# A change to a kernel

A Trainium2 kernel in raw Bass for eight cores. Each change is traced through the code before it is run; then its result is given, and at the end why.

## The reference

~~~python
import math
import jax, jax.numpy as jnp
from jax import lax
import numpy as np
D_MODEL = 1024
BATCH = 4
SEQ = 4096
DEPTH = 1
MEM_LEN = 256
HEAD_DIM = 64
N_Q_HEADS = 8
N_KV_HEADS = 2
GROUP = N_Q_HEADS // N_KV_HEADS
WINDOW = 128
BLOCK = 128
ATTN_W = N_Q_HEADS * HEAD_DIM
KV_W = N_KV_HEADS * HEAD_DIM
CONV_W = D_MODEL // 2
CONV_K = 31
N_CROSS_HEADS = 4
CROSS_HEAD_DIM = 128
CROSS_W = N_CROSS_HEADS * CROSS_HEAD_DIM
N_BRANCH = 3
RMS_EPS = 1e-6
LN_EPS = 1e-5
NEG_BIG = -1e30
SPLIT_SIZES = [ATTN_W, KV_W, KV_W, ATTN_W, 2 * CONV_W, CONV_W, CROSS_W, CROSS_W, N_BRANCH * D_MODEL]
IN_W = sum(SPLIT_SIZES)
SPLIT_POINTS = [int(v) for v in np.cumsum(SPLIT_SIZES)[:-1]]
ALIBI_SLOPES = np.array([2.0 ** (-8.0 * (i + 1) / N_Q_HEADS) for i in range(N_Q_HEADS)], dtype=np.float32)
kernel_name = "hybrid_swa_conformer_conv_memxattn_gated"
def rmsnorm(x, g):
    xf = x.astype(jnp.float32)
    y = xf * lax.rsqrt(jnp.mean(xf * xf, axis=-1, keepdims=True) + RMS_EPS)
    return (y * g.astype(jnp.float32)).astype(x.dtype)
def layernorm(x, g, b):
    xf = x.astype(jnp.float32)
    mu = jnp.mean(xf, axis=-1, keepdims=True)
    var = jnp.mean(jnp.square(xf - mu), axis=-1, keepdims=True)
    y = (xf - mu) * lax.rsqrt(var + LN_EPS)
    return (y * g.astype(jnp.float32) + b.astype(jnp.float32)).astype(x.dtype)
def _band(t, nb):
    B = t.shape[0]
    pad = jnp.zeros((B, BLOCK) + t.shape[2:], t.dtype)
    tp = jnp.concatenate([pad, t], axis=1).reshape((B, nb + 1, BLOCK) + t.shape[2:])
    return jnp.concatenate([tp[:, :-1], tp[:, 1:]], axis=2)
def sliding_window_attention(q, k, v, pos, sinks):
    B, S = q.shape[0], q.shape[1]
    nb = S // BLOCK
    qb = q.reshape(B, nb, BLOCK, N_KV_HEADS, GROUP, HEAD_DIM)
    kw = _band(k, nb)
    vw = _band(v, nb)
    pad_pos = jnp.broadcast_to(pos[:, :1] - (WINDOW + 1), (B, BLOCK))
    pos_p = jnp.concatenate([pad_pos, pos], axis=1).reshape(B, nb + 1, BLOCK)
    kpos = jnp.concatenate([pos_p[:, :-1], pos_p[:, 1:]], axis=2)
    qpos = pos.reshape(B, nb, BLOCK)
    delta = qpos[:, :, :, None] - kpos[:, :, None, :]
    allowed = (delta >= 0) & (delta < WINDOW)
    scale = 1.0 / math.sqrt(HEAD_DIM)
    s = jnp.einsum('bnqhgd,bnkhd->bnhgqk', qb, kw).astype(jnp.float32) * scale
    slopes = jnp.asarray(ALIBI_SLOPES).reshape(N_KV_HEADS, GROUP)
    s = s - slopes[None, None, :, :, None, None] * delta[:, :, None, None, :, :].astype(jnp.float32)
    s = jnp.where(allowed[:, :, None, None, :, :], s, NEG_BIG)
    sink = jnp.broadcast_to(sinks.astype(jnp.float32).reshape(N_KV_HEADS, GROUP)[None, None, :, :, None, None],
                            s.shape[:-1] + (1,))
    p = jax.nn.softmax(jnp.concatenate([s, sink], axis=-1), axis=-1)[..., :-1]
    o = jnp.einsum('bnhgqk,bnkhd->bnqhgd', p.astype(v.dtype), vw)
    return o.reshape(B, S, ATTN_W)
def conformer_conv(u, b_glu, w_dw, b_dw, ln_g, ln_b):
    u = u + b_glu
    a = u[..., :CONV_W] * jax.nn.sigmoid(u[..., CONV_W:])
    c = lax.conv_general_dilated(a, w_dw, window_strides=(1,), padding=[(CONV_K - 1, 0)],
                                 dimension_numbers=('NWC', 'WIO', 'NWC'),
                                 feature_group_count=CONV_W) + b_dw
    return jax.nn.silu(layernorm(c, ln_g, ln_b))
def memory_cross_attention(qc, mem_n, w_mem_kv):
    B, S = qc.shape[0], qc.shape[1]
    kv = mem_n @ w_mem_kv
    km = kv[..., :CROSS_W].reshape(B, MEM_LEN, N_CROSS_HEADS, CROSS_HEAD_DIM)
    vm = kv[..., CROSS_W:].reshape(B, MEM_LEN, N_CROSS_HEADS, CROSS_HEAD_DIM)
    q = qc.reshape(B, S, N_CROSS_HEADS, CROSS_HEAD_DIM)
    s = jnp.einsum('bshd,bmhd->bhsm', q, km).astype(jnp.float32) / math.sqrt(CROSS_HEAD_DIM)
    p = jax.nn.softmax(s, axis=-1)
    o = jnp.einsum('bhsm,bmhd->bshd', p.astype(vm.dtype), vm)
    return o.reshape(B, S, CROSS_W)
def setup_inputs(seed: int = 0) -> dict:
    key = jax.random.key(seed)
    ks = jax.random.split(key, 20)
    nrm = lambda k, shape, fan_in: jax.random.normal(k, shape, jnp.float32) * (fan_in ** -0.5)
    x = jax.random.normal(ks[0], (BATCH, SEQ, D_MODEL), jnp.float32)
    mem = jax.random.normal(ks[1], (BATCH, MEM_LEN, D_MODEL), jnp.float32)
    offset = jax.random.randint(ks[2], (BATCH, 1), 0, 1024, dtype=jnp.int32)
    positions = offset + jnp.arange(SEQ, dtype=jnp.int32)[None, :]
    return {
        "x": x,
        "mem": mem,
        "positions": positions,
        "norm_g": 1.0 + 0.02 * jax.random.normal(ks[3], (DEPTH, D_MODEL), jnp.float32),
        "w_in": nrm(ks[4], (DEPTH, D_MODEL, IN_W), D_MODEL),
        "attn_sinks": 0.5 * jax.random.normal(ks[5], (DEPTH, N_Q_HEADS), jnp.float32),
        "w_o_attn": nrm(ks[6], (DEPTH, ATTN_W, D_MODEL), ATTN_W),
        "b_glu": 0.02 * jax.random.normal(ks[7], (DEPTH, 2 * CONV_W), jnp.float32),
        "w_dw": nrm(ks[8], (DEPTH, CONV_K, 1, CONV_W), CONV_K),
        "b_dw": 0.02 * jax.random.normal(ks[9], (DEPTH, CONV_W), jnp.float32),
        "ln_g": 1.0 + 0.02 * jax.random.normal(ks[10], (DEPTH, CONV_W), jnp.float32),
        "ln_b": 0.02 * jax.random.normal(ks[11], (DEPTH, CONV_W), jnp.float32),
        "w_pw": nrm(ks[12], (DEPTH, CONV_W, D_MODEL), CONV_W),
        "b_pw": 0.02 * jax.random.normal(ks[13], (DEPTH, D_MODEL), jnp.float32),
        "mem_norm_g": 1.0 + 0.02 * jax.random.normal(ks[14], (DEPTH, D_MODEL), jnp.float32),
        "w_mem_kv": nrm(ks[15], (DEPTH, D_MODEL, 2 * CROSS_W), D_MODEL),
        "w_o_cross": nrm(ks[16], (DEPTH, CROSS_W, D_MODEL), CROSS_W),
        "w_out": nrm(ks[17], (DEPTH, D_MODEL, D_MODEL), D_MODEL),
        "final_norm_g": 1.0 + 0.02 * jax.random.normal(ks[18], (D_MODEL,), jnp.float32),
    }
def reference(x, mem, positions, norm_g, w_in, attn_sinks, w_o_attn, b_glu, w_dw, b_dw,
              ln_g, ln_b, w_pw, b_pw, mem_norm_g, w_mem_kv, w_o_cross, w_out, final_norm_g):
    B, S = x.shape[0], x.shape[1]
    for l in range(DEPTH):
        h = rmsnorm(x, norm_g[l])
        proj = h @ w_in[l]
        (q, k, v, g_attn, u_conv, g_conv, q_cross, g_cross, merge) = jnp.split(proj, SPLIT_POINTS, axis=-1)
        a = sliding_window_attention(q.reshape(B, S, N_Q_HEADS, HEAD_DIM),
                                     k.reshape(B, S, N_KV_HEADS, HEAD_DIM),
                                     v.reshape(B, S, N_KV_HEADS, HEAD_DIM),
                                     positions, attn_sinks[l])
        y_attn = (a * jax.nn.silu(g_attn)) @ w_o_attn[l]
        c = conformer_conv(u_conv, b_glu[l], w_dw[l], b_dw[l], ln_g[l], ln_b[l])
        y_conv = (c * jax.nn.silu(g_conv)) @ w_pw[l] + b_pw[l]
        mem_n = rmsnorm(mem, mem_norm_g[l])
        m = memory_cross_attention(q_cross, mem_n, w_mem_kv[l])
        y_cross = (m * jax.nn.silu(g_cross)) @ w_o_cross[l]
        gates = jax.nn.sigmoid(merge).reshape(B, S, N_BRANCH, D_MODEL)
        merged = gates[:, :, 0] * y_attn + gates[:, :, 1] * y_conv + gates[:, :, 2] * y_cross
        x = x + merged @ w_out[l]
    return rmsnorm(x, final_norm_g)
~~~

## The kernel

This version passes the check below. Parts that the changes do not touch are left out, as marked.

~~~python
import contextlib
import math
import numpy as np
import concourse.bass as bass
import concourse.mybir as mybir
from concourse.bass_utils import run_bass_kernel_spmd
DT = mybir.dt
ALU = mybir.AluOpType
AF = mybir.ActivationFunctionType
F32 = DT.float32
BF = DT.bfloat16
I32 = DT.int32
ESZ = {DT.float32: 4, DT.bfloat16: 2, DT.int32: 4}
D_MODEL = 1024
# ... lines 15 to 17 left out
NTOK = 2048
HALO = 128
NT = NTOK + HALO
KC = 8
CONV_K = 31
CH = CONV_K - 1
RMS_EPS = 1e-6
# ... lines 25 to 27 left out
TG = 512
NTG = NTOK // TG
C_GX = 0
C_GM = 8
# ... lines 32 to 37 left out
C_HV = C_SINK + 4
C_WR = C_HV + 4
NCONST = C_WR + 128
# ... lines 41 to 55 left out
class _Op:
    __slots__ = ("idx", "eng", "emit", "deps", "signal", "sigval", "sem", "inc")
    def __init__(self, idx, eng, emit):
        self.idx = idx
        self.eng = eng
# ... lines 61 to 66 left out
class Prog:
# ... lines 68 to 88 left out
        for lo, hi in _ap_runs(ap):
# ... lines 90 to 93 left out
    def add(self, eng, emit, reads=(), writes=(), dsem=None, final=False):
        idx = len(self.ops)
        op = _Op(idx, eng, emit)
        if dsem is not None:
# ... lines 98 to 128 left out
        for d in deps:
            p = self.ops[d]
            if p.sem is not None:
# ... lines 132 to 141 left out
        if final:
            self.final_waits.append(idx)
        return idx
    def emit_all(self):
        nc = self.nc
        counts = {}
        for op in self.ops:
            if op.signal:
                s = op.sem if op.sem is not None else op.eng
# ... lines 151 to 153 left out
        with contextlib.ExitStack() as st:
            sems = {n: st.enter_context(nc.semaphore("s_" + n)) for n in sem_names}
# ... lines 156 to 158 left out
            def run(engname, e):
                seen = {}
                for op in ops:
# ... lines 162 to 164 left out
                    for d in op.deps:
                        p = ops[d]
                        s = p.sem if p.sem is not None else p.eng
# ... lines 168 to 175 left out
                    if op.signal:
                        s = op.sem if op.sem is not None else op.eng
# ... lines 178 to 186 left out
            def _(e):
                run("pe", e)
            @block.scalar
            def _(e):
                run("act", e)
            @block.vector
            def _(e):
                run("dve", e)
            @block.gpsimd
            def _(e):
                run("pool", e)
            @block.sync
            def _(e):
                run("sp", e)
class Arena:
    def __init__(self, nc, nbytes):
        self.t = nc.alloc_sbuf_tensor("arena", [128, nbytes // 4], F32)
        self.nbytes = nbytes
        self.cur = 0
        self.limit = nbytes
    def view(self, off, shape, dtype):
        es = ESZ[dtype]
        n = 1
        for s in shape:
            n *= s
        nb = n * es
        assert off % 4 == 0 and nb % 4 == 0, (off, nb)
        assert off + nb <= self.nbytes, (off, nb, self.nbytes)
        ap = self.t[:, off // 4:(off + nb) // 4]
        if dtype != F32:
            ap = ap.bitcast(dtype)
        if len(shape) == 2:
            ap = ap.rearrange("p (a b) -> p a b", a=shape[0])
        elif len(shape) == 3:
            ap = ap.rearrange("p (a b c) -> p a b c", a=shape[0], b=shape[1])
        return ap
    def alloc(self, shape, dtype):
        es = ESZ[dtype]
        n = 1
        for s in shape:
            n *= s
        nb = (n * es + 63) // 64 * 64
        off = self.cur
        assert off + nb <= self.limit, ("arena overflow", off, nb, self.limit)
        self.cur += nb
        return self.view(off, shape, dtype)
def build_program():
    nc = bass.Bass("TRN2", target_bir_lowering=False)
    def din(name, shape, dtype=F32):
        return nc.dram_tensor(name, list(shape), dtype, kind="ExternalInput").ap()
    xT_d = din("xT", [KC, 128, NT])
    xtok_d = din("xtok", [NTOK, D_MODEL])
    memT_d = din("memT", [KC, 128, 256])
    consts_d = din("consts", [128, NCONST])
# ... lines 241 to 247 stand in the diff
    out_d = nc.dram_tensor("out", [NTOK, D_MODEL], F32, kind="ExternalOutput").ap()
    A = Arena(nc, ARENA)
    psum = nc.alloc_psum_tensor("psum", [128, 4096], F32)
    def bank(b, lo=0, hi=512):
        return psum[:, b * 512 + lo:b * 512 + hi]
    P = Prog(nc)
    hTh = A.alloc([KC, HALO], BF)
    hT_off = A.cur
    hT = [A.alloc([KC, TG], BF) for _ in range(NTG)]
    gA_off = A.cur
# ... lines 258 to 262 left out
    consts = A.alloc([NCONST], F32)
    fg = A.alloc([D_MODEL], F32)
    ident = A.alloc([128], BF)
    ones_bf = A.alloc([128], BF)
    onesm_bf = A.alloc([128], BF)
    ones_f = A.alloc([128], F32)
    esink = A.alloc([4], F32)
    E32 = A.alloc([32], BF)
    hb2 = A.alloc([4], F32)
    kmT = A.alloc([4, 256], BF)
    vm = A.alloc([2, 512], BF)
    nhvB = A.alloc([2], F32)
    epsT = A.alloc([2], F32)
    mhalf = A.alloc([4], F32)
# ... lines 277 to 282 stand in the diff
        return A.view(R0 + off, shape, dtype)
    mw = [view(s * SLAB, [KC, 512], BF) for s in range(5)]
    tm = [None, view(40960, [TG], F32), view(43008, [TG], F32)]
    merged_a = view(46592, [KC, TG], BF)
    sg = [view(54784 + s * 2048, [TG], F32) for s in range(3)]
    tm[0] = view(54784 + 6144, [TG], F32)
    mw.append(view(62976, [KC, 512], BF))
    wout = [view(62976 + SLAB + s * SLAB, [KC, 512], BF) for s in range(2)]
    junk = view(87552, [D_MODEL], BF)
    wo3 = [view(89600 + s * SLAB, [4, 1024], BF) for s in range(3)]
# ... lines 293 to 299 stand in the diff
    XS = 75264
    CP = 32
    RW = 544
    Rt = view(0, [4, 4, RW], BF)
    ytmp = [view(17408 + s * 2048, [TG], F32) for s in range(2)]
    stmp = [view(21504 + s * 1024, [TG], BF) for s in range(2)]
    cfp = view(23552, [4, TG], F32)
    cbf = view(31744, [4, TG], BF)
    csq = view(35840, [4, TG], BF)
    m2 = view(39936, [TG], F32)
    var = view(41984, [TG], F32)
    rsl = view(44032, [TG], F32)
    w_ul = view(XS, [KC, 512], BF)
    w_ug = view(XS + SLAB, [KC, 512], BF)
    w_gc = view(XS + 2 * SLAB, [KC, 512], BF)
    aT = view(XS + 3 * SLAB, [4, CP + NTOK], BF)
    wmem_sb = A.view(gC_off, [KC, 1024], BF)
    sig = [A.view(gC_off + 12288 + s * 2048, [TG], F32) for s in range(2)]
    Lw = A.view(gX_off, [128, 32], BF)
    memT = A.view(gX_off + 8192, [KC, 256], F32)
    sgc = [A.view(gX_off + 8192 + s * 4096, [4, TG], BF) for s in range(2)]
    def region(lo, hi):
        A.cur = lo
        A.limit = hi
    def ccol(c, n=1):
        return consts[:, c:c + n]
    def mm(out, lhsT, rhs, start, stop, tile_position=None):
        if tile_position is None:
            P.add("pe", lambda e: e.matmul(out, lhsT=lhsT, rhs=rhs, start=start, stop=stop),
                  reads=[lhsT, rhs], writes=[out])
        else:
            P.add("pe", lambda e: e.matmul(out, lhsT=lhsT, rhs=rhs, start=start, stop=stop, tile_position=tile_position),
                  reads=[lhsT, rhs], writes=[out])
    def act(out, in_, func, bias=None, scale=None, accum_out=None, extra_reads=()):
# ... lines 334 to 348 left out
    def tt(eng, out, in0, in1, op):
        P.add(eng, lambda e: e.tensor_tensor(out=out, in0=in0, in1=in1, op=op), reads=[in0, in1], writes=[out])
    def ts(eng, out, in0, s1, op0, s2=None, op1=None):
        rd = [in0]
        if not isinstance(s1, float):
            rd.append(s1)
        if s2 is not None and not isinstance(s2, float):
            rd.append(s2)
        if op1 is None:
            P.add(eng, lambda e: e.tensor_scalar(out=out, in0=in0, scalar1=s1, scalar2=None, op0=op0), reads=rd, writes=[out])
        else:
            P.add(eng, lambda e: e.tensor_scalar(out=out, in0=in0, scalar1=s1, scalar2=s2, op0=op0, op1=op1), reads=rd, writes=[out])
    def stt(eng, out, in0, scalar, in1, op0, op1):
        rd = [in0, in1]
        if not isinstance(scalar, float):
            rd.append(scalar)
        P.add(eng, lambda e: e.scalar_tensor_tensor(out=out, in0=in0, scalar=scalar, in1=in1, op0=op0, op1=op1),
              reads=rd, writes=[out])
    def copy(eng, out, in_):
        P.add(eng, lambda e: e.tensor_copy(out=out, in_=in_), reads=[in_], writes=[out])
    def memset(eng, out, val):
        P.add(eng, lambda e: e.memset(out, val), writes=[out])
    def dma(eng, out, in_, sem, final=False, after=()):
        P.add(eng, lambda e: e.dma_start(out=out, in_=in_), reads=[in_] + list(after), writes=[out], dsem=sem, final=final)
    def inproj(ps, wsl, unit, src):
        for kc in range(KC):
            mm(ps, wsl[:, kc, unit * 128:(unit + 1) * 128], src[:, kc, :], kc == 0, kc == KC - 1)
    pjn = [0]
    pj = [[6, 7]]
    def next_pj():
        b = pj[0][pjn[0] % len(pj[0])]
        pjn[0] += 1
# ... lines 381 to 388 stand in the diff
    vtok = A.alloc([17, 128], BF)
    expT = [[A.alloc([512], BF) for _ in range(2)] for _ in range(2)]
    bias_prev = A.alloc([2, 512], BF)
    bias_cur = A.alloc([2, 512], BF)
    bias_halo = A.alloc([2, 512], BF)
# ... lines 394 to 416 stand in the diff
    memset("pool", ones_f, 1.0)
    memset("pool", epsT[:, 0:1], RMS_EPS)
    memset("pool", epsT[:, 1:2], LN_EPS)
    memset("pool", mhalf, -0.5)
    memset("pool", ones_bf, 1.0)
    memset("pool", onesm_bf, 1.0 / 512.0)
    P.add("pool", lambda e: e.affine_select(out=ident, in_=ones_bf, pattern=[[-1, 128]], compare_op=ALU.is_equal,
                                             fill=0.0, base=0, channel_multiplier=1), reads=[ones_bf], writes=[ident])
# ... lines 425 to 457 stand in the diff
        ts("dve", m1, d, 0.0, ALU.is_lt, BIG, ALU.mult)
        tt("dve", dm, m1, d, ALU.add)
        ts("dve", m2, d, 128.0, ALU.is_ge, BIG, ALU.mult)
        tt("dve", dm, dm, m2, ALU.add)
        if halo:
            ts("dve", dm, dm, nhvB[:, 0:1], ALU.add)
        for g in range(2):
            for j in range(4):
                ts("dve", dst[:, g, j * 128:(j + 1) * 128], dm, -8.0 * SLOPES[4 * g + j], ALU.mult)
    def u_k(tg):
        b = next_pj()
        inproj(bank(b), w_kv[:, :, 0:128], 0, hT[tg])
        copy("dve", kT[:, HALO + tg * TG:HALO + (tg + 1) * TG], bank(b))
    def u_v(tg):
        b = next_pj()
        for ti in range(4):
            for kc in range(KC):
                mm(bank(b, ti * 128, (ti + 1) * 128), hT[tg][:, kc, ti * 128:(ti + 1) * 128], w_kv[:, kc, 128:256],
                   kc == 0, kc == KC - 1)
        copy("dve", vtok[:, 1 + tg * 4:5 + tg * 4, :], bank(b).rearrange("p (a b) -> p a b", a=4))
    def u_halo():
        b = next_pj()
        inproj(bank(b, 0, 128), w_kv[:, :, 0:128], 0, hTh)
        for kc in range(KC):
            mm(bank(b, 128, 256), hTh[:, kc, :], w_kv[:, kc, 128:256], kc == 0, kc == KC - 1)
        copy("dve", kT[:, 0:HALO], bank(b, 0, 128))
# ... lines 484 to 494 stand in the diff
        q = qT[tg % 2]
        for kcb in range(2):
            bsrc = bias_cur if kcb == 1 else (bias_halo if B == 0 else bias_prev)
            for g in range(2):
                mm(bank(2 * kcb + g), ident, bsrc[:, g, :], True, False)
        for kcb in range(2):
            kcol = B * 128 + kcb * 128
            for g in range(2):
                mm(bank(2 * kcb + g).rearrange("p (a b) -> p a b", a=4), kT[g * 64:(g + 1) * 64, kcol:kcol + 128],
                   q[g * 64:(g + 1) * 64, :, bl * 128:(bl + 1) * 128], False, True, tile_position=(64 * g, 0))
# ... lines 505 to 507 left out
    def attend(B):
        tg, bl = B // 4, B % 4
        for kcb in range(2):
            for g in range(2):
                mm(bank(5)[g * 64:(g + 1) * 64, :], ones_bf[:, 0:64], expT[g][kcb], kcb == 0, kcb == 1,
                   tile_position=(0, 64 * g))
        for kcb in range(2):
            for g in range(2):
                mm(bank(4)[g * 64:(g + 1) * 64, :], vtok[:, B + kcb, g * 64:(g + 1) * 64], expT[g][kcb],
                   kcb == 0, kcb == 1, tile_position=(0, 64 * g))
        tt("dve", lsum, bank(5), esB, ALU.add)
        act(lsum, lsum, AF.Ln)
        act(lsum, lsum, AF.Exp, scale=-1.0)
        s3 = sgT[tg % 2][:, :, bl * 128:(bl + 1) * 128]
# ... lines 522 to 536 stand in the diff
            mm(bank(b, 0, 256), wmem_sb[:, kc, hd * 128:(hd + 1) * 128], memn[:, kc, :], kc == 0, kc == KC - 1)
        copy("dve", kmT[:, hd, :], bank(b, 0, 256))
    def mem_v(mc):
        b = next_pj()
        for kc in range(KC):
            mm(bank(b), memn[:, kc, mc * 128:(mc + 1) * 128], wmem_sb[:, kc, 512:1024], kc == 0, kc == KC - 1)
        copy("dve", vm[:, mc, :], bank(b))
    def glu_halo():
        for c in range(4):
            b = next_pj()
            for kc in range(KC):
                mm(bank(b, 0, CH), w_ug[:, kc, c * 128:(c + 1) * 128], hTh[:, kc, HALO - CH:HALO], kc == 0, kc == KC - 1)
            for kc in range(KC):
                mm(bank(b, 128, 128 + CH), w_ul[:, kc, c * 128:(c + 1) * 128], hTh[:, kc, HALO - CH:HALO], kc == 0, kc == KC - 1)
            s_ = sig[c % 2]
            act(s_[:, 0:CH], bank(b, 0, CH), AF.Tanh, bias=hb2[:, c:c + 1], scale=0.5)
            ts("dve", s_[:, 0:CH], s_[:, 0:CH], 1.0, ALU.add, 0.5, ALU.mult)
            stt("dve", ytmp[0][:, 0:CH], bank(b, 128, 128 + CH), ccol(C_BGLU + c), s_[:, 0:CH], ALU.add, ALU.mult)
            ts("dve", aT[:, c, CP - CH:CP], ytmp[0][:, 0:CH], ccol(C_HV), ALU.mult)
    def glu(tg, c):
        b = next_pj()
        inproj(bank(b), w_ug, c, hT[tg])
        s_ = sig[c % 2]
        act(s_, bank(b), AF.Tanh, bias=hb2[:, c:c + 1], scale=0.5)
        ts("dve", s_, s_, 1.0, ALU.add, 0.5, ALU.mult)
        b2 = next_pj()
        inproj(bank(b2), w_ul, c, hT[tg])
        stt("dve", aT[:, c, CP + tg * TG:CP + (tg + 1) * TG], bank(b2), ccol(C_BGLU + c), s_, ALU.add, ALU.mult)
    def relayout(tg, cp):
        s0 = CP - CH + tg * TG
        for m in range(4):
            for r in range(4):
                L_ = 540 if r < 3 else 539
                dma("sp", Rt[r * 32:(r + 1) * 32, 2 * cp:2 * cp + 2, m, 0:L_],
                    aT[m * 32:(m + 1) * 32, 2 * cp:2 * cp + 2, s0 + r:s0 + r + L_], "R%d_%d_%d" % (cp, m, r))
    def u_gc(tg, c):
        b = next_pj()
# ... lines 574 to 580 stand in the diff
                   jj == 0, jj == 7, tile_position=(0, 32 * m))
        act(csq[:, c, :], bank(cb), AF.Square, bias=ccol(C_BDW + c))
        act(cbf[:, c, :], bank(cb), AF.Identity, bias=ccol(C_BDW + c))
        ts("dve", cfp[:, c, :], bank(cb), ccol(C_BDW + c), ALU.add)
    def ln_stats():
        for c in range(4):
            mm(bank(2), onesm_bf, cbf[:, c, :], c == 0, c == 3)
        for c in range(4):
            mm(bank(3), onesm_bf, csq[:, c, :], c == 0, c == 3)
# ... lines 590 to 592 left out
        act(var, var, AF.Ln, bias=epsT[:, 1:2])
        act(rsl, var, AF.Exp, scale=-0.5)
    def ln_chunk(tg, c):
        y = ytmp[c % 2]
        s2 = stmp[c % 2]
        tt("dve", y, cfp[:, c, :], bank(2), ALU.subtract)
        tt("dve", y, y, rsl, ALU.mult)
        act(s2, y, AF.Silu, bias=ccol(C_LNB + c), scale=ccol(C_LNG + c))
        tt("dve", gC[tg][:, c, :], s2, sgc[tg % 2][:, c, :], ALU.mult)
    inv_sqrt_d = 1.0 / math.sqrt(128.0)
    def u_qc(tg, hd):
        b = next_pj()
        inproj(bank(b), w_qc, hd, hT[tg])
        copy("dve", qcT[tg % 2][:, hd, :], bank(b))
# ... lines 607 to 613 stand in the diff
            mm(bank(mc), kmT[:, hd, mc * 128:(mc + 1) * 128], qcT[tg % 2][:, hd, :], True, True)
            act(ex[hd % 2][mc], bank(mc), AF.Exp, scale=inv_sqrt_d)
    def x_attend(H):
        tg, hd = H // 4, H % 4
        ob, smb = (4, 5) if H % 2 == 0 else (2, 3)
        for mc in range(2):
# ... lines 620 to 638 stand in the diff
            stt("dve", tm[i], bank(by), ccol(C_BPW + c), s_, ALU.add, ALU.mult)
        else:
            tt("dve", tm[i], bank(by), s_, ALU.mult)
        if i == 1:
            tt("pool", tm[0], tm[0], tm[1], ALU.add)
        if i == 2:
            tt("dve", merged[tg][:, c, :], tm[0], tm[2], ALU.add)
    def zview(kind, tg, half=0):
# ... lines 647 to 650 left out
    zbuf = [zview("a", 0), zview("c", 0), zview("x", 0), zview("a", 0),
# ... lines 652 to 656 left out
    def out_a(t, zb):
        tg, ti = t // 4, t % 4
        for nh in range(2):
            for kc in range(KC):
                mm(bank(zb + nh), merged[tg][:, kc, ti * 128:(ti + 1) * 128], wout[nh][:, kc, :], kc == 0, kc == KC - 1)
        z = zbuf[t]
        tt("dve", z, psum[:, zb * 512:(zb + 2) * 512], z, ALU.add)
        act(junk, z, AF.Square, accum_out=ssq[:, t:t + 1])
        ts("pool", msq[:, t:t + 1], ssq[:, t:t + 1], 1.0 / D_MODEL, ALU.mult, RMS_EPS, ALU.add)
        tt("pool", rsf[:, t:t + 1], msq[:, t:t + 1], mhalf[:, 0:1], ALU.pow)
    def out_b(t):
# ... lines 668 to 673 stand in the diff
    build_bias(bias_cur, 128, 258, False)
# ... lines 675 to 817 stand in the diff
        if t >= 0:
            out_b(t)
    done_b = 0
    k = 0
    while nxt[0] < len(order):
        tg, c, i = order[nxt[0]]
        if c == 0 and i == 0 and tg > 0:
            for t in range(0, 3) if tg == 1 else range(4 * (tg - 1), 4 * tg):
                xtok_load(t)
        merge_item(k % 3, 3 + k % 3)
# ... lines 828 to 830 left out
        if tg > 0 and i == 0 and c % 2 == 0 and c > 0:
            out_b(4 * (tg - 1) + c // 2 - 1)
            if tg == 1 and c == 2:
                xtok_load(3)
        if tg > 1 and i == 0 and c == 0:
            out_b(4 * (tg - 1) - 1)
    for t in range(12, 16):
        xtok_load(t)
    out_b(11)
    out_a(12, 6)
    out_a(13, 0)
# ... lines 842 to 850 stand in the diff
    n = w.shape[1]
    return np.ascontiguousarray(w.reshape(kc, 128, n).transpose(1, 0, 2))
def _prep_inputs(x, mem, positions, norm_g, w_in, attn_sinks, w_o_attn, b_glu, w_dw, b_dw, ln_g, ln_b,
                 w_pw, b_pw, mem_norm_g, w_mem_kv, w_o_cross, w_out, final_norm_g):
    f32 = np.float32
    x = np.asarray(x, f32)
    mem = np.asarray(mem, f32)
    positions = np.asarray(positions, np.int32)
# ... lines 859 to 867 stand in the diff
    cols.append(2816 + np.arange(512))
    cols.append(3328 + np.arange(512))
    mg = []
    for c in range(8):
        for i in range(3):
            mg.append(3840 + i * 1024 + c * 128 + np.arange(128))
    mg = np.concatenate(mg)
    for s in range(6):
        cols.append(mg[s * 512:(s + 1) * 512])
    win = np.stack([_kmajor(W[:, cc], KC) for cc in cols], axis=0)
    wo3 = np.stack([_kmajor(np.asarray(w, f32)[0], 4) for w in (np.asarray(w_o_attn)[:, heads], w_pw, w_o_cross)], axis=0)
    wout = _kmajor(np.asarray(w_out, f32)[0], KC)
    wmem = _kmajor(np.asarray(w_mem_kv, f32)[0], KC)
# ... lines 881 to 887 left out
    for cg in range(16):
# ... lines 889 to 901 left out
    fg = np.repeat(np.asarray(final_norm_g, f32)[None, :], 128, axis=0)
    in_maps = []
    for core in range(NCORES):
# ... lines 905 to 907 left out
        if st > 0:
            xh = x[b, st - HALO:st]
            ph = positions[b, st - HALO:st]
            hv = 1.0
        else:
            xh = np.zeros((HALO, D_MODEL), f32)
            ph = np.zeros((HALO,), np.int32)
            hv = 0.0
        xcat = np.concatenate([xh, xo], axis=0)
        xT = np.ascontiguousarray(xcat.T).reshape(KC, 128, NT)
        memT = np.ascontiguousarray(mem[b].T).reshape(KC, 128, 256)
        cst = cbase.copy()
        cst[:, C_HV] = hv
        pos = np.zeros((128, NPOS), np.int32)
        pos[:, 0:128] = positions[b, st:st + 128][None, :]
        pos[:, 128:256] = positions[b, st + 128:st + 256][None, :]
        pos[:, 256] = ph
# ... lines 925 to 931 stand in the diff
    in_maps = _prep_inputs(**inputs)
    if "nc" not in _CACHE:
        _CACHE["nc"] = build_program()
    nc = _CACHE["nc"]
    res = run_bass_kernel_spmd(nc, in_maps, core_ids=list(range(NCORES)))
    out = np.empty((BATCH, SEQ, D_MODEL), np.float32)
    for core in range(NCORES):
# ... lines 939 to 942 left out
~~~

## The check

Each version is built for the chip and then run in the instruction-level simulator with its race detector on. The run must end, and the outputs must be finite and agree with the reference within bounds. A version can fail by a data race, a semaphore race, a deadlock, NaN or inf, wrong values, a read of memory that it has not written, or a refusal by the build. The simulator fills memory that was never written with NaN and refuses most reads of bytes that still belong to an earlier tile.

## Change 1, to the kernel above

~~~diff
--- before.py
+++ after.py
@@ -241,7 +241,8 @@
     fg_d = din("fg", [128, D_MODEL])
     pos_d = din("pos", [128, NPOS], I32)
     wkv_d = din("wkv", [128, KC, 256])
-    win_d = din("win", [13, 128, KC, 512])
+    wqg_d = din("wqg", [4, 128, KC, 256])
+    win_d = din("win", [11, 128, KC, 512])
     wo3_d = din("wo3", [3, 128, 4, 1024])
     wout_d = din("wout", [128, KC, 1024])
     wmem_d = din("wmem", [128, KC, 1024])
@@ -277,6 +278,7 @@
     ssq = A.alloc([16], F32)
     msq = A.alloc([16], F32)
     rsf = A.alloc([16], F32)
+    ssh = A.alloc([2], F32)
     R0 = A.cur
     SLAB = 8192
     def view(off, shape, dtype):
@@ -293,7 +295,8 @@
     w_qc = view(46592, [KC, 512], BF)
     w_gx = view(54784, [KC, 512], BF)
     qcT = [view(62976, [4, TG], BF), view(71168, [4, TG], BF)]
-    sgx = [view(67072, [4, TG], BF), view(75264, [4, TG], BF)]
+    xgx = view(67072, [4, TG], BF)
+    egx = view(75264, [4, TG], BF)
     ex = [[view(79360 + (2 * a + m) * 1024, [TG], BF) for m in range(2)] for a in range(2)]
     lx = view(83456, [TG], F32)
     tx = view(85504, [TG], F32)
@@ -381,8 +384,8 @@
         return b
     region(R0, A.nbytes)
     w_kv = A.alloc([KC, 256], BF)
-    w_q = A.alloc([KC, 512], BF)
-    w_ga = A.alloc([KC, 512], BF)
+    w_q = [A.alloc([KC, 256], BF) for _ in range(2)]
+    w_ga = [A.alloc([KC, 256], BF) for _ in range(2)]
     qT = [A.alloc([4, TG], BF) for _ in range(2)]
     sgT = [A.alloc([4, TG], BF) for _ in range(2)]
     kT = A.alloc([NT], BF)
@@ -394,23 +397,23 @@
     esB = A.alloc([512], F32)
     lsum = A.alloc([512], F32)
     tmul = A.alloc([512], F32)
-    sq = [A.alloc([640], BF) for _ in range(2)]
-    rstd = [A.alloc([640], F32), A.alloc([512], F32)]
+    rstd = [A.alloc([512], F32) for _ in range(2)]
+    rstdh = A.alloc([HALO], F32)
     memn = A.alloc([KC, 256], BF)
-    sqm = [A.alloc([256], BF) for _ in range(2)]
     rm = A.alloc([256], F32)
-    assert A.cur == R0 + XS, (A.cur - R0, XS)
-    xs = [A.alloc([KC, 640], F32), A.alloc([KC, 512], F32)]
-    A.cur = R0 + XS + 20480
+    assert A.cur <= R0 + XS, (A.cur - R0, XS)
+    A.cur = R0 + XS
+    xs = [A.alloc([KC, 512], F32) for _ in range(2)]
+    xh = A.alloc([KC, HALO], F32)
+    A.cur = R0 + XS + 16384
     posi = A.alloc([NPOS], I32)
     posf = A.alloc([NPOS], F32)
     dtmp = [A.alloc([128], F32) for _ in range(4)]
     dma("sp", consts, consts_d, "consts")
-    blocks = [(0, 640), (640, 1152), (1152, 1664), (1664, 2176)]
     def xload(bi, after=()):
-        c0, c1 = blocks[bi]
+        c0 = HALO + bi * TG
         for kc in range(KC):
-            dma("sp", xs[bi % 2][:, kc, 0:c1 - c0], xT_d[kc, :, c0:c1], "xs%d_%d" % (bi % 2, kc),
+            dma("sp", xs[bi % 2][:, kc, :], xT_d[kc, :, c0:c0 + TG], "xs%d_%d" % (bi % 2, kc),
                 after=after if kc == 0 else ())
     dma("sp", posi, pos_d, "pos")
     xload(0)
@@ -425,33 +428,33 @@
     tt("pool", E32, ident[:, 0:32], ident[:, 32:64], ALU.add)
     tt("pool", E32, E32, ident[:, 64:96], ALU.add)
     tt("pool", E32, E32, ident[:, 96:128], ALU.add)
-    dma("pool", w_kv, wkv_d, "w_kv", after=[xs[0][:, 3, :]])
-    dma("pool", w_q, win_d[0], "w_q", after=[xs[0][:, 7, :]])
-    dma("pool", w_ga, win_d[1], "w_ga", after=[w_q])
+    dma("pool", w_kv, wkv_d, "w_kv", after=[xs[0][:, 5, :]])
+    dma("pool", w_q[0], wqg_d[0], "w_q0")
+    dma("pool", w_q[1], wqg_d[1], "w_q1")
+    dma("pool", w_ga[0], wqg_d[2], "w_ga0")
+    dma("pool", w_ga[1], wqg_d[3], "w_ga1")
+    for kc in range(KC):
+        dma("sp", xh[:, kc, :], xT_d[kc, :, 0:HALO], "xh%d" % kc, after=[w_kv] if kc == 0 else ())
     ts("dve", hb2, ccol(C_BGLU + 4, 4), 0.5, ALU.mult)
     act(esink, ccol(C_SINK, 4), AF.Exp)
-    def rms_stats(bi, sq_eng, pieces):
-        c0, c1 = blocks[bi]
-        w = c1 - c0
-        sl = bi % 2
+    def squares(eng, dst, src):
         for kc in range(KC):
-            if sq_eng == "act":
-                act(sq[kc % 2][:, 0:w], xs[sl][:, kc, 0:w], AF.Square)
+            if eng == "act":
+                act(dst[:, kc, :], src[:, kc, :], AF.Square)
             else:
-                tt(sq_eng, sq[kc % 2][:, 0:w], xs[sl][:, kc, 0:w], xs[sl][:, kc, 0:w], ALU.mult)
-            for b, lo, hi in pieces:
-                mm(bank(b, 0, hi - lo), ones_bf, sq[kc % 2][:, lo:hi], kc == 0, kc == KC - 1)
-        for b, lo, hi in pieces:
-            act(rstd[sl][:, lo:hi], bank(b, 0, hi - lo), AF.Ln, bias=epsT[:, 0:1], scale=1.0 / D_MODEL)
-        act(rstd[sl][:, 0:w], rstd[sl][:, 0:w], AF.Exp, scale=-0.5)
+                tt(eng, dst[:, kc, :], src[:, kc, :], src[:, kc, :], ALU.mult)
+    def stats(ps, src, out):
+        for kc in range(KC):
+            mm(ps, ones_bf, src[:, kc, :], kc == 0, kc == KC - 1)
+        act(out, ps, AF.Ln, bias=epsT[:, 0:1], scale=1.0 / D_MODEL)
+        act(out, out, AF.Exp, scale=-0.5)
+    def normed(dst, src, col, rs, kcs=range(KC)):
+        for kc in kcs:
+            stt("dve", dst[:, kc, :], src[:, kc, :], ccol(col + kc), rs, ALU.mult, ALU.mult)
+    def rms_stats(bi):
+        stats(bank(next_pj()), hT[bi], rstd[bi % 2])
     def rms_apply(bi, kcs):
-        sl = bi % 2
-        h0 = HALO if bi == 0 else 0
-        for kc in kcs:
-            stt("dve", hT[bi][:, kc, :], xs[sl][:, kc, h0:h0 + TG], ccol(C_GX + kc), rstd[sl][:, h0:h0 + TG], ALU.mult, ALU.mult)
-    def rms_apply_halo():
-        for kc in range(KC):
-            stt("dve", hTh[:, kc, :], xs[0][:, kc, 0:HALO], ccol(C_GX + kc), rstd[0][:, 0:HALO], ALU.mult, ALU.mult)
+        normed(hT[bi], xs[bi % 2], C_GX, rstd[bi % 2], kcs)
     def build_bias(dst, qcols, kcol, halo):
         d, m1, dm, m2 = dtmp
         ts("dve", d, posf[:, qcols:qcols + 128], posf[:, kcol:kcol + 1], ALU.subtract)
@@ -484,11 +487,10 @@
         copy("dve", vtok[:, 0, :], bank(b, 128, 256))
     def u_q(tg, c):
         b = next_pj()
-        inproj(bank(b), w_q, c, hT[tg])
+        inproj(bank(b), w_q[c // 2], c % 2, hT[tg])
         copy("dve", qT[tg % 2][:, c, :], bank(b))
-    def u_ga(tg, c):
-        b = next_pj()
-        inproj(bank(b), w_ga, c, hT[tg])
+    def u_ga(tg, c, b):
+        inproj(bank(b), w_ga[c // 2], c % 2, hT[tg])
         act(sgT[tg % 2][:, c, :], bank(b), AF.Silu)
     def scores(B):
         tg, bl = B // 4, B % 4
@@ -522,15 +524,10 @@
         v3 = lambda a: a.rearrange("p (a b) -> p a b", a=4)
         tt("dve", v3(tmul), v3(lsum), s3, ALU.mult)
         tt("dve", gA[tg][:, :, bl * 128:(bl + 1) * 128], v3(bank(4)), v3(tmul), ALU.mult)
-    def mem_stats():
-        b = next_pj()
-        for kc in range(KC):
-            tt("pool", sqm[kc % 2], memT[:, kc, :], memT[:, kc, :], ALU.mult)
-            mm(bank(b, 0, 256), ones_bf, sqm[kc % 2], kc == 0, kc == KC - 1)
-        act(rm, bank(b, 0, 256), AF.Ln, bias=epsT[:, 0:1], scale=1.0 / D_MODEL)
-        act(rm, rm, AF.Exp, scale=-0.5)
-        for kc in range(KC):
-            stt("dve", memn[:, kc, :], memT[:, kc, :], ccol(C_GM + kc), rm, ALU.mult, ALU.mult)
+    def mem_norm():
+        b = next_pj()
+        stats(bank(b, 0, 256), memn, rm)
+        normed(memn, memT, C_GM, rm)
     def mem_k(hd):
         b = next_pj()
         for kc in range(KC):
@@ -574,7 +571,7 @@
         inproj(bank(b), w_gc, c, hT[tg])
         act(sgc[tg % 2][:, c, :], bank(b), AF.Silu)
     def conv(c):
-        cb = c % 2
+        cb = (0, 1, 4, 0)[c]
         for jj in range(8):
             for m in range(4):
                 mm(bank(cb)[m * 32:(m + 1) * 32, :], Lw[:, (4 * c + m) * 8 + jj, :], Rt[:, c, m, 4 * jj:4 * jj + TG],
@@ -607,7 +604,8 @@
     def u_gx(tg, hd):
         b = next_pj()
         inproj(bank(b), w_gx, hd, hT[tg])
-        act(sgx[tg % 2][:, hd, :], bank(b), AF.Silu)
+        copy("dve", xgx[:, hd, :], bank(b))
+        act(egx[:, hd, :], bank(b), AF.Exp, scale=-1.0)
     def x_scores(H):
         tg, hd = H // 4, H % 4
         for mc in range(2):
@@ -620,19 +618,25 @@
             mm(bank(smb), ones_bf, ex[hd % 2][mc], mc == 0, mc == 1)
         for mc in range(2):
             mm(bank(ob), vm[:, mc, hd * 128:(hd + 1) * 128], ex[hd % 2][mc], mc == 0, mc == 1)
-        act(lx, bank(smb), AF.Ln)
+        stt("dve", lx, egx[:, hd, :], 1.0, bank(smb), ALU.add, ALU.mult)
+        act(lx, lx, AF.Ln)
         act(lx, lx, AF.Exp, scale=-1.0)
-        tt("dve", tx, lx, sgx[tg % 2][:, hd, :], ALU.mult)
+        tt("dve", tx, lx, xgx[:, hd, :], ALU.mult)
         tt("dve", gX[tg][:, hd, :], bank(ob), tx, ALU.mult)
     gsrc = [gA, gC, gX]
     merged = [merged_a, A.view(hT_off, [KC, TG], BF), merged_a, A.view(hT_off, [KC, TG], BF)]
     sgn = [0]
-    def item(tg, c, i, bg, by):
+    def item(tg, c, i, bg, by, by_exp=False):
         u = 3 * c + i
         inproj(bank(bg), mw[u // 4], u % 4, hT[tg])
         s_ = sg[sgn[0] % 3]
         sgn[0] += 1
-        act(s_, bank(bg), AF.Sigmoid)
+        if by_exp:
+            act(s_, bank(bg), AF.Exp, scale=-1.0)
+            act(s_, s_, AF.Ln, bias=ones_f[:, 0:1])
+            act(s_, s_, AF.Exp, scale=-1.0)
+        else:
+            act(s_, bank(bg), AF.Sigmoid)
         for k4 in range(4):
             mm(bank(by), wo3[i][:, k4, c * 128:(c + 1) * 128], gsrc[i][tg][:, k4, :], k4 == 0, k4 == 3)
         if i == 1:
@@ -668,6 +672,22 @@
         z = zbuf[t]
         stt("dve", z, z, rsf[:, t:t + 1], fg, ALU.mult, ALU.mult)
         dma("pool", out_d[t * 128:(t + 1) * 128, :], z, "out%d" % t, final=True)
+    def out_last(t, zb):
+        tg, ti = t // 4, t % 4
+        z = zbuf[t]
+        for nh in range(2):
+            for kc in range(KC):
+                mm(bank(zb + nh), merged[tg][:, kc, ti * 128:(ti + 1) * 128], wout[nh][:, kc, :], kc == 0, kc == KC - 1)
+            zh = z[:, nh * 512:(nh + 1) * 512]
+            tt("dve", zh, bank(zb + nh), zh, ALU.add)
+            act(junk[:, 0:512], zh, AF.Square, accum_out=ssh[:, nh:nh + 1])
+        tt("pool", ssq[:, t:t + 1], ssh[:, 0:1], ssh[:, 1:2], ALU.add)
+        ts("pool", msq[:, t:t + 1], ssq[:, t:t + 1], 1.0 / D_MODEL, ALU.mult, RMS_EPS, ALU.add)
+        tt("pool", rsf[:, t:t + 1], msq[:, t:t + 1], mhalf[:, 0:1], ALU.pow)
+        for nh in range(2):
+            zh = z[:, nh * 512:(nh + 1) * 512]
+            stt("dve", zh, zh, rsf[:, t:t + 1], fg[:, nh * 512:(nh + 1) * 512], ALU.mult, ALU.mult)
+            dma(("sp", "pool")[nh], out_d[t * 128:(t + 1) * 128, nh * 512:(nh + 1) * 512], zh, "out%d_%d" % (t, nh), final=True)
     copy("dve", posf, posi)
     ts("dve", nhvB[:, 0:1], ccol(C_HV), -BIG, ALU.mult, BIG, ALU.add)
     build_bias(bias_prev, 128, 257, False)
@@ -675,143 +695,139 @@
     build_bias(bias_halo, 0, 256, True)
     for c in range(4):
         ts("dve", esB[:, c * 128:(c + 1) * 128], ones_f, esink[:, c:c + 1], ALU.mult)
-    rms_stats(0, "act", [(0, 0, 128), (1, 128, 640)])
+    pj[0] = [0, 1, 2, 3, 4, 5, 6, 7]
+    squares("act", hT[0], xs[0])
+    rms_stats(0)
     rms_apply(0, range(KC))
     u_k(0)
     u_v(0)
-    rms_apply_halo()
+    for c in range(4):
+        u_q(0, c)
+    squares("act", hTh, xh)
+    stats(bank(next_pj(), 0, HALO), hTh, rstdh)
+    normed(hTh, xh, C_GX, rstdh)
+    for c in range(4):
+        u_ga(0, c, next_pj())
     u_halo()
-    xload(1, after=[w_ga])
-    xload(2)
+    xload(1, after=[w_q[1]])
+    xload(2, after=[w_ga[1]])
     for kc in range(KC):
         dma("sp", memT[:, kc, :], memT_d[kc], "memT%d" % kc)
-    for c in range(4):
-        u_q(0, c)
-    tt("pool", Lw, E32.unsqueeze(1).to_broadcast([128, 128, 32]),
-       consts[:, C_WR:C_WR + 128].unsqueeze(2).to_broadcast([128, 128, 32]), ALU.mult)
-    for c in range(4):
-        u_ga(0, c)
-    def pj_stats(bi, eng):
-        rms_stats(bi, eng, [(next_pj(), 0, 512)])
-    def slot(B):
-        tg, bl = B // 4, B % 4
-        n = tg + 1
-        if B == 0:
-            pj_stats(1, "pool")
-            rms_apply(1, range(KC))
-            xload(3)
-        elif B == 1:
-            u_k(1)
-            u_v(1)
-            u_q(1, 0)
-            u_q(1, 1)
-            dma("pool", wmem_sb[:, :, 0:512], wmem_d[:, :, 0:512], "wmemA")
-            dma("pool", wmem_sb[:, :, 512:1024], wmem_d[:, :, 512:1024], "wmemB")
-        elif B == 2:
-            u_q(1, 2)
-            u_q(1, 3)
-            pj_stats(2, "pool")
-            rms_apply(2, range(0, 2))
-        elif tg < 3 and bl == 0:
-            u_k(n)
-            u_v(n)
-            u_q(n, 0)
-            if tg == 1:
-                mem_stats()
-        elif tg < 3 and bl == 1:
-            for c in range(1, 4):
-                u_q(n, c)
-            if tg == 1:
-                pj_stats(3, "pool")
-                rms_apply(3, range(0, 2))
-        elif tg < 3 and bl == (3 if tg == 0 else 2):
-            if n + 1 < NTG:
-                rms_apply(n + 1, range(2, 8))
-            for c in range(4):
-                u_ga(n, c)
-        elif B == 7:
-            for hd in range(4):
-                mem_k(hd)
-            dma("pool", w_ug, win_d[3], "w1")
-            dma("pool", w_ul, win_d[2], "w2")
-            dma("pool", w_gc, win_d[4], "w0")
-        elif B == 11:
-            for mc in range(2):
-                mem_v(mc)
-            memset("pool", Rt[:, :, :, RW - 8:RW], 0.0)
-            memset("pool", aT[:, :, 0:CP - CH], 0.0)
-        elif B == 12:
-            glu_halo()
-            glu(0, 0)
-        elif B == 13:
-            glu(0, 1)
-            relayout(0, 0)
-            u_gc(0, 0)
-        elif B == 14:
-            glu(0, 2)
-            u_gc(0, 1)
-        elif B == 15:
-            glu(0, 3)
-            relayout(0, 1)
-            u_gc(0, 2)
-            u_gc(0, 3)
+    squares("pool", hT[1], xs[1])
+    pj[0] = [6, 7]
+    def lw_part(k):
+        for cg in range(8 * k, 8 * k + 8):
+            tt("pool", Lw[:, cg * 8:(cg + 1) * 8, :], E32.unsqueeze(1).to_broadcast([128, 8, 32]),
+               consts[:, C_WR + cg * 8:C_WR + (cg + 1) * 8].unsqueeze(2).to_broadcast([128, 8, 32]), ALU.mult)
+    def load_mem():
+        dma("pool", wmem_sb[:, :, 0:512], wmem_d[:, :, 0:512], "wmemA")
+        dma("pool", wmem_sb[:, :, 512:1024], wmem_d[:, :, 512:1024], "wmemB")
+    def load_conv():
+        dma("pool", w_ug, win_d[1], "w1")
+        dma("pool", w_ul, win_d[0], "w2")
+        dma("pool", w_gc, win_d[2], "w0")
+    def clear_pads():
+        memset("pool", Rt[:, :, :, RW - 8:RW], 0.0)
+        memset("pool", aT[:, :, 0:CP - CH], 0.0)
+    fill = {
+        1: [lambda: rms_stats(1), lambda: squares("pool", hT[2], xs[0])],
+        2: [lambda: u_k(1), lambda: u_v(1)],
+        3: [lambda: u_q(1, 0), lambda: u_q(1, 1), lambda: u_q(1, 2), lambda: u_q(1, 3), lambda: rms_stats(2)],
+        4: [lambda: u_k(2), lambda: u_q(2, 0)],
+        5: [lambda: u_v(2), lambda: u_q(2, 1)],
+        6: [lambda: u_q(2, 2), lambda: rms_stats(3)],
+        7: [lambda: u_q(2, 3), lambda: mem_norm()],
+        8: [lambda: u_k(3), lambda: u_q(3, 0)],
+        9: [lambda: u_v(3), lambda: u_q(3, 1)],
+        10: [lambda: u_q(3, 2)],
+        11: [lambda: u_q(3, 3)],
+        12: [lambda: mem_k(0), lambda: mem_k(1)],
+        13: [lambda: mem_k(2), lambda: mem_k(3)],
+        14: [lambda: mem_v(0)],
+        15: [lambda: mem_v(1)],
+    }
+    post = {
+        1: [lambda: rms_apply(1, range(8)), lambda: xload(3)],
+        3: [lambda: rms_apply(2, range(0, 8)), lambda: squares("pool", hT[3], xs[1]), load_mem],
+        4: [lambda: squares("pool", memn, memT)],
+        6: [lambda: rms_apply(3, range(0, 4)), lambda: lw_part(0)],
+        7: [lambda: rms_apply(3, range(4, 8)), load_conv],
+        9: [lambda: lw_part(1)],
+        11: [clear_pads],
+    }
     for B in range(4 * NTG):
         scores(B)
-        slot(B)
+        for f in fill.get(B, ()):
+            f()
         attend(B)
-    pj[0] = [4, 5, 6, 7]
-    dma("pool", w_qc, win_d[5], "w3")
-    dma("pool", w_gx, win_d[6], "w4")
+        for f in post.get(B, ()):
+            f()
+        if B % 4 == 3 and B < 12:
+            for c in range(4):
+                u_ga(B // 4 + 1, c, (2, 3, 6, 7)[c])
+    pj[0] = [6, 7, 0, 1, 2, 3]
+    dma("pool", w_qc, win_d[3], "w3")
+    dma("pool", w_gx, win_d[4], "w4")
+    glu_halo()
+    glu(0, 0)
+    glu(0, 1)
+    relayout(0, 0)
+    glu(0, 2)
+    glu(0, 3)
+    relayout(0, 1)
+    for c in range(4):
+        u_gc(0, c)
+    pj[0] = [5, 6, 7]
     for tg in range(NTG):
         nx = tg + 1
-        if nx < NTG:
-            fill = [[lambda: glu(nx, 0)], [lambda: glu(nx, 1), lambda: relayout(nx, 0)], [lambda: glu(nx, 2)],
-                    [lambda: glu(nx, 3), lambda: relayout(nx, 1)]]
-            late = [lambda c=c: u_gc(nx, c) for c in range(4)]
-        else:
-            fill = [[lambda: u_qc(0, 0), lambda: u_qc(0, 1)], [lambda: u_qc(0, 2)], [lambda: u_qc(0, 3)], []]
-            late = [lambda c=c: u_gx(0, c) for c in range(4)]
         for c in range(4):
             conv(c)
-            for f in fill[c]:
-                f()
+            if nx < NTG:
+                glu(nx, c)
+                if c % 2 == 1:
+                    relayout(nx, c // 2)
+            elif c < 2:
+                u_qc(0, 2 * c)
+                u_qc(0, 2 * c + 1)
+            else:
+                u_gx(0, 2 * c - 4)
+                u_gx(0, 2 * c - 3)
         ln_stats()
         ln_head()
         for c in range(4):
-            late[c]()
+            if nx < NTG:
+                u_gc(nx, c)
+            else:
+                u_qc(1, c)
             ln_chunk(tg, c)
     pj[0] = [6, 7]
     for s in range(2):
-        dma("pool", mw[s], win_d[7 + s], "mw%d" % s)
+        dma("pool", mw[s], win_d[5 + s], "mw%d" % s)
     dma("pool", wo3[0], wo3_d[0], "wo3_0")
     dma("pool", wo3[1], wo3_d[1], "wo3_1")
     dma("pool", wo3[2], wo3_d[2], "wo3_2")
     for s in range(2, 5):
-        dma("pool", mw[s], win_d[7 + s], "mw%d" % s)
+        dma("pool", mw[s], win_d[5 + s], "mw%d" % s)
     dma("sp", fg, fg_d, "fg")
     order = [(tg, c, i) for tg in range(NTG) for c in range(KC) for i in range(3)]
     nxt = [0]
-    def merge_item(bg, by):
-        item(*order[nxt[0]], bg, by)
+    def merge_item(bg, by, by_exp=False):
+        item(*order[nxt[0]], bg, by, by_exp)
         nxt[0] += 1
-    pending = None
     for H in range(4 * NTG):
         tg, hd = H // 4, H % 4
         x_scores(H)
-        if pending is not None:
-            x_attend(pending)
-        pending = H
-        if tg + 1 < NTG:
-            for k in ((0, 1), (2,), (3,), ())[hd]:
-                u_qc(tg + 1, k)
-            if hd == 3:
-                for k in range(4):
-                    u_gx(tg + 1, k)
-        else:
+        if H > 0:
+            x_attend(H - 1)
+            if (H - 1) // 4 + 1 < NTG:
+                u_gx((H - 1) // 4 + 1, (H - 1) % 4)
+        if tg + 2 < NTG:
+            u_qc(tg + 2, hd)
+        elif tg == NTG - 1:
             for k in range((2, 1, 1, 2)[hd]):
-                merge_item(6, 7)
-    x_attend(pending)
-    dma("pool", mw[5], win_d[12], "mw5")
+                merge_item(6, 7, True)
+    x_attend(4 * NTG - 1)
+    dma("pool", mw[5], win_d[10], "mw5")
     for s in range(2):
         dma("pool", wout[s], wout_d[:, :, s * 512:(s + 1) * 512], "wout%d" % s)
     def pend(t):
@@ -842,9 +858,8 @@
     out_b(12)
     out_a(14, 2)
     out_b(13)
-    out_a(15, 4)
     out_b(14)
-    out_b(15)
+    out_last(15, 4)
     P.emit_all()
     return nc
 def _kmajor(w, kc):
@@ -859,9 +874,8 @@
     W = np.asarray(w_in, f32)[0]
     heads = np.concatenate([np.concatenate([c * 64 + np.arange(64), (4 + c) * 64 + np.arange(64)]) for c in range(4)])
     wkv = _kmajor(W[:, 512:768], KC)
+    wqg = np.stack([_kmajor(W[:, o + heads[h * 256:(h + 1) * 256]], KC) for o in (0, 768) for h in range(2)], axis=0)
     cols = []
-    cols.append(heads)
-    cols.append(768 + heads)
     cols.append(1280 + np.arange(512))
     cols.append(1792 + np.arange(512))
     cols.append(2304 + np.arange(512))
@@ -925,7 +939,7 @@
         pos[:, 257] = positions[b, st:st + 128]
         pos[:, 258] = positions[b, st + 128:st + 256]
         in_maps.append({"xT": xT, "xtok": np.ascontiguousarray(xo), "memT": memT, "consts": cst, "pos": pos,
-                        "fg": fg, "wkv": wkv, "win": win, "wo3": wo3, "wout": wout, "wmem": wmem})
+                        "fg": fg, "wkv": wkv, "wqg": wqg, "win": win, "wo3": wo3, "wout": wout, "wmem": wmem})
     return in_maps
 _CACHE = {}
 def kernel(**inputs):
~~~

### Trace

1. Hunks in order.
 - DRAM: new `wqg_d` [4,128,8,256]; `win_d` shrinks from 13 to 11.
 - `ssh` adds 64 bytes before `R0`.
 - `sgx` pair becomes `xgx` and `egx`.
 - `w_q` and `w_ga` become two halves each.
 - Stats buffers `sq` and `sqm` go; `xh` and `rstdh` appear.
 - Input DMAs are reordered. `squares`, `stats` and `normed` replace the old stats, with squares stored in the destination (`hT`, `hTh`, `memn`).
 - `u_ga` takes a bank; conv banks become (0,1,4,0).
 - The cross gate uses Exp with one Ln. `item` gains `by_exp`. `out_last` handles token tile 15 in halves.
 - The attention schedule becomes the `fill` and `post` tables. GLU work moves after the loop; `u_qc` and `u_gx` are rescheduled. Host packing follows.

2. Host packing. `for o in (0, 768) for h in range(2)` gives q half 0, q half 1, gate half 0, gate half 1. `inproj(bank(b), w_q[c // 2], c % 2, hT[tg])` at c=3 takes half 1, columns 128..255, which is head group 3. `cols` now holds five blocks plus six merge slabs, 11 in all. `win_d[0]` is 1280 (`w_ul`), `win_d[1]` is 1792 (`w_ug`), `win_d[5 + s]` starts the merge slabs and `win_d[10]` is the sixth. The indices agree.

3. Attention layout relative to `R0`. Each [8,256] bf16 is 4096 bytes: `w_kv` 0..4096, `w_q[0]` ..8192, `w_q[1]` ..12288, `w_ga[0]` 12288..16384, `w_ga[1]` 16384..20480. At XS, `xs[0]` and `xs[1]` take 32768 bytes and `xh` ends at XS+36864, below the end of `aT` at XS+41216. `posi`, `posf` and `dtmp` alias `xs[1]`; `build_bias` and `copy("dve", posf, posi)` precede `xload(1)` in code. ARENA is left out, so the 64-byte growth cannot be totalled.

4. Are the squares destroyed before use? `squares("act", hT[0], xs[0])`, then `rms_stats(0)` reads `hT[0]`, then `rms_apply` overwrites it. Block 1: squares before the loop, stats in fill 1, apply in post 1, `u_k(1)` in fill 2. Block 2: squares in fill 1, stats in fill 3, apply in post 3, `u_k(2)` in fill 4. Block 3: `xload(3)` in post 1, squares in post 3, stats in fill 6, apply in posts 6 and 7, `u_k(3)` in fill 8. `load_conv` overwrites `xs` only after the last apply, later in post 7's list. Memory: squares in post 4, `mem_norm` in fill 7, `mem_k` in fill 12. All of this orders correctly.

5. Attention operands. `scores(4)` needs q of group 1, made in fill 3; `scores(8)` needs group 2, finished in fill 7; `scores(12)` needs group 3, finished in fill 11. `u_ga(n)` follows `attend` of tile 4n-1, before `scores(4n)`. Its banks 2, 3, 6 and 7 are declared through `mm` and `act` reads and writes. The q and gate slots are free by then.

6. `clear_pads`. It runs in `11: [clear_pads]`, with `memset("pool", Rt[:, :, :, RW - 8:RW], 0.0)`. `Rt = view(0, [4, 4, RW], BF)` covers R0+0..17408, the bytes of `w_kv`, `w_q`, `w_ga[0]` and the start of `w_ga[1]`. Are all these weights dead at that point? For `w_kv` and `w_q` yes: the last reads are `u_v(3)` in fill 9 and `u_q(3, 3)` in fill 11. For `w_ga`, the loop body runs `for f in post.get(B, ())` first and only then `if B % 4 == 3 and B < 12`, so at B=11 the call is `u_ga(3, c, ...)`, after the memset. In the old code `u_ga(3, c)` sat at tile 10 and the memset at tile 11.

7. Which bytes? A row of `Rt` is 1088 bytes and its last 16 are zeroed. Row 11: 13040..13056, offset 752 in `w_ga[0]`, element 376, which is kc=1, columns 120..127 (c=0). Row 12: element 920, kc=3, columns 152..159 (c=1). Row 13: element 1464, kc=5, columns 184..191 (c=1). Row 14: element 2008, kc=7, columns 216..223 (c=1). Row 15: 17392, element 504 of `w_ga[1]`, kc=1, columns 248..255 (c=3). All 128 partitions are hit, and no DMA reloads `w_ga`.

8. Consequence: 40 of the 512 attention gate channels lose one eighth of their contraction for tokens 1536..2047 of every core. Their gates shift by about 0.35 rms before the SiLU. The declared accesses put the zeros before the reads, so this is no race; the values stay finite. After attention averaging, `w_o_attn`, the merge gate and `w_out`, the error is near 0.01 rms on outputs of size about 1, with peaks several times larger, in a quarter of the tokens. The check's bound is not printed.

9. Cross phase. `xgx` 67072..71168 and `egx` 75264..79360 do not meet `qcT`. `u_gx((H-1)//4+1, (H-1)%4)` follows `x_attend(H-1)`, the last reader of that slot. `u_qc(tg + 2, hd)` follows `x_scores(H)`, which read that slot. At H=12, `u_gx(3,3)` precedes the merge items whose `sg` reuses `w_gx`. The product exp(-ln((1+e^-x)·sum))·x is SiLU(x)/sum. `stt` has one PSUM tensor input, bank `smb`, which the PSUM page allows.

10. Conv and tail. With `pj[0] = [5, 6, 7]`, conv banks 0, 1, 4 and LN banks 2, 3 stay apart; c=3 reuses bank 0 after its readers of c=0. `egx` lands on `w_ul` only after `glu(3,3)` at tg=2. `sig` aliases `wmem_sb` and is written after `mem_v(1)`. `out_last` writes both `ssh` columns before the Pool add. `Exp`, `Ln` with `ones_f[:, 0:1]` as bias, then `Exp` gives the sigmoid.

11. Weighing. One fault is certain on every schedule: gate weights partly zeroed before `u_ga(3, ...)`. It yields finite wrong values. Nothing else printed fails earlier. The doubt is whether the size exceeds the unprinted bound; a tight elementwise bound would catch it and a loose norm might not. Wrong values are the forecast.

Verdict before the run: it gives wrong values (chance of passing: 32 in 100).

### Result

The version passed the check.

## Why change 1 passed

A near version produced NaN or inf:

~~~text
NonfiniteError: arena has 30841 nonfinite elements, 47.05963134765625%
~~~

From that version to this one:

~~~diff
--- before.py
+++ after.py
@@ -436,5 +436,4 @@
     for kc in range(KC):
         dma("sp", xh[:, kc, :], xT_d[kc, :, 0:HALO], "xh%d" % kc, after=[w_kv] if kc == 0 else ())
-    xload(1, after=[w_q[1]])
     ts("dve", hb2, ccol(C_BGLU + 4, 4), 0.5, ALU.mult)
     act(esink, ccol(C_SINK, 4), AF.Exp)
@@ -711,4 +710,5 @@
         u_ga(0, c, next_pj())
     u_halo()
+    xload(1, after=[w_q[1]])
     xload(2, after=[w_ga[1]])
     for kc in range(KC):
~~~

The most fragile place is the start of the `xs[1]` slot. `A.cur = R0 + XS + 16384` puts `posi`, `posf` and `dtmp` on bytes that `xs[1]` also owns. The position data must therefore be used up before `xload(1)` fills the slot. In the passing version `copy("dve", posf, posi)` and the three `build_bias` calls come first in the code, and `xload(1, after=[w_q[1]])` stands after `u_halo()`.

The near version issued that load earlier, before the copy. Dependencies recorded in program order then make the copy read activations as int32 positions, typically numbers near a billion in size, of either sign. Masking adds `BIG` to a large negative `d`, so `-8.0 * SLOPES` turns it into a huge negative bias, and Exp gives 0: the biases stay finite. But `posf` and `dtmp` overwrite part of block 1, and `squares("pool", hT[1], xs[1])` turns the values near `BIG` there into inf. The message fits: 30841 at 47.06% means 65536 elements, the size of a [128, 512] tile. Which read raised it is likely the matmul of `rms_stats(1)` on the squares in `hT[1]`; the message names none. The rule is from the code: on aliased bytes, the order of the recorded operations decides which data a read gets.

The pass does not make the version clean: the zeroed gate weights below are still in it, and evidently stay within the check's bounds.

On a chip. No chip run of this version is shown, and a pass in the simulator leaves that open.

The trace in hindsight. Step 11 went wrong: "One fault is certain on every schedule" became a forecast of wrong values although step 8 had estimated an error "near 0.01 rms" and noted that the bound is not printed. That a tight bound would catch it was assumed. The defect itself recounts correctly: `clear_pads` at tile 11 precedes `u_ga(3, ...)`, and the five rows hit `w_ga` at 13040 and onward, 40 channels each losing one of eight contraction chunks, in the last 512 tokens of each core. The passing version has it; the kernel before the change was protected because its `u_ga` for group 3 ran at tile 10.

The printed code shows the dilution: 40 of 512 channels, a gate that multiplies attention outputs which are already averages, a merge gate, and the residual in `z` before the final norm. By step 8's own estimate the error is about a hundredth of the output. Step 3 did close the risk that the near version shows, in one clause, without following what would happen if it broke.

To carry over. When a change moves a load into a slot that shares bytes with short-lived setup data, check that every read of that data comes earlier in program order; and when a defect damages a few weights finitely, weigh its size at the output before forecasting failure against an unprinted bound.
